# A change to a kernel

A Trainium2 kernel in Tile. Each change is traced through the code before it is run; then its result is given, and at the end why.

## The inputs

From the reference program:

~~~python
D_MODEL = 1024
BATCH = 1
SEQ = 1024
DEPTH = 1
MIX_WIDTH = D_MODEL
ATTN_WIDTH = MIX_WIDTH // 2
CONV_WIDTH = MIX_WIDTH - ATTN_WIDTH
HEAD_DIM = 64
N_HEADS = ATTN_WIDTH // HEAD_DIM
DILATED_PATTERNS = ((128, 1), (512, 4), (2048, 16))
CONV_KERNEL = 31
N_EXPERTS = 16
CAPACITY_FACTOR = 2
D_FF_EXPERT = 2816
ROPE_THETA = 10000.0
EPS = 1e-6
NEG_INF = -1e30
IN_COLS = 3 * ATTN_WIDTH + 2 * CONV_WIDTH
kernel_name = "hybrid_dilated_attn_conformer_ec_moe"
_drawn_inputs = setup_inputs
def setup_inputs(seed: int = 0) -> dict:
    key = jax.random.key(seed)
    ks = jax.random.split(key, 16)
    f32 = jnp.float32
    nrm = lambda k, shape, scale: jax.random.normal(k, shape, f32) * scale
    return {
        "x": jax.random.normal(ks[0], (BATCH, SEQ, D_MODEL), f32),
        "norm1_g": 1.0 + nrm(ks[1], (D_MODEL,), 0.02),
        "w_in": nrm(ks[2], (D_MODEL, IN_COLS), D_MODEL ** -0.5),
        "q_norm_g": 1.0 + nrm(ks[3], (HEAD_DIM,), 0.02),
        "k_norm_g": 1.0 + nrm(ks[4], (HEAD_DIM,), 0.02),
        "conv_dw_w": nrm(ks[5], (CONV_KERNEL, CONV_WIDTH), CONV_KERNEL ** -0.5),
        "conv_dw_b": nrm(ks[6], (CONV_WIDTH,), 0.01),
        "conv_ln_g": 1.0 + nrm(ks[7], (CONV_WIDTH,), 0.02),
        "conv_ln_b": nrm(ks[8], (CONV_WIDTH,), 0.01),
        "w_out": nrm(ks[9], (MIX_WIDTH, D_MODEL), MIX_WIDTH ** -0.5),
        "norm2_g": 1.0 + nrm(ks[10], (D_MODEL,), 0.02),
        "w_router": nrm(ks[11], (D_MODEL, N_EXPERTS), D_MODEL ** -0.5),
        "w1": nrm(ks[12], (N_EXPERTS, D_MODEL, D_FF_EXPERT), D_MODEL ** -0.5),
        "w3": nrm(ks[13], (N_EXPERTS, D_MODEL, D_FF_EXPERT), D_MODEL ** -0.5),
        "w2": nrm(ks[14], (N_EXPERTS, D_FF_EXPERT, D_MODEL), D_FF_EXPERT ** -0.5),
    }
def setup_inputs(seed=0):
    import zlib
    import numpy as np
    out = dict(_drawn_inputs(seed))
    spreads = {}
    factors = {'norm1_g': 4.393,
     'q_norm_g': 8.0,
     'k_norm_g': 8.0,
     'conv_dw_b': 5.033,
     'conv_ln_g': 4.456,
     'conv_ln_b': 8.0,
     'norm2_g': 3.995}
    for name, (base, spread) in spreads.items():
        noise = np.random.default_rng([zlib.crc32(name.encode()), seed]).standard_normal(out[name].shape)
        drawn = base * np.exp(spread * noise) if base else spread * noise
        out[name] = __import__('jax').numpy.asarray(drawn.astype(out[name].dtype))
    for name, factor in factors.items():
        out[name] = (out[name] * factor).astype(out[name].dtype)
    return out
~~~

## The kernel

This version passes the check below. Parts that the changes do not touch are left out, as marked.

~~~python
import itertools
import math
from collections import deque
from contextlib import ExitStack
from functools import partial
import numpy as np
import concourse.bass as bass
import concourse.tile as tile
from concourse import mybir
from concourse.masks import make_identity
F32 = mybir.dt.float32
F32R = mybir.dt.float32r
I32 = mybir.dt.int32
U32 = mybir.dt.uint32
BF16 = mybir.dt.bfloat16
AF = mybir.ActivationFunctionType
ALU = mybir.AluOpType
AX = mybir.AxisListType
P = 128
S = 1024
D = 1024
H = 8
HD = 64
NE = 16
CAP = 128
FF = 2816
EPS = 1e-6
NEG = -1.0e30
TAPS = 31
PADC = 15
VW = 128
NT = S // P
NTILE = 11
VTAPS = (13, 7)
GC = 0
LOADS = {1: 2, 4: 6}
FA, FQ, FV = (5, 6), ((7, 4, 1), (5, 4, 1)), (6, 6, 3, 0)
def build(ctx, tc, nc, I, out, dbg=None, stop=None):
    dbg = dbg or {}
    V, A, G, T = nc.vector, nc.scalar, nc.gpsimd, nc.tensor
    slots = ctx.enter_context(tc.tile_pool(name="slots", bufs=1))
    small = ctx.enter_context(tc.tile_pool(name="small", bufs=1))
    dram = ctx.enter_context(tc.tile_pool(name="dram", bufs=1, space=bass.MemoryType.DRAM))
    uid = [0]
    def nm(s):
        uid[0] += 1
        return f"{s}_{uid[0]}"
    def slot(i, shape, dt=F32, name="t"):
        return slots.tile([P] + list(shape), dt, tag=f"s{i}", name=nm(name))
    def wide(i, shape, dt=F32, name="b"):
        return slots.tile([P] + list(shape), dt, tag=f"b{i}", name=nm(name))
    def sm(shape, dt=F32, name="c", tag="", bufs=None):
        return small.tile(list(shape), dt, name=nm(name), tag=tag or nm(name), bufs=bufs)
    banks = {}
    def psS(name="S"):
        return banks["S"].tile([P, 2, 512], F32, tag="S", name=nm(name))
    def psA(name="A"):
        return banks["pool"].tile([P, 512], F32, tag="A", name=nm(name))
    def psB(name="B"):
        return banks["pool"].tile([P, 512], F32, tag="B", name=nm(name))
    def psC(name="C"):
        return banks["pool"].tile([P, 2, 512], F32, tag="C", name=nm(name))
    def psT(name="T"):
        return banks["pool"].tile([P, 512], F32, tag="T", name=nm(name))
    def psM(name="M"):
        return banks["pool"].tile([P, 512], F32, tag="M", name=nm(name))
    def psum_pool(name):
        return tc.tile_pool(name=name, bufs=2, space=bass.MemoryType.PSUM)
    def mm3(ps, xh, xl, wh, wl, start, stop_):
        T.matmul(ps, xh, wh, start=start, stop=False)
        T.matmul(ps, xh, wl, start=False, stop=False)
        T.matmul(ps, xl, wh, start=False, stop=stop_)
    def rsqrt(x, n, name):
        r = None
        for r in rsqrt_steps(x, n, name):
            pass
        return r
# ... lines 78 to 80 left out
        V.tensor_scalar(a.bitcast(I32), x.bitcast(I32), 1, None, op0=ALU.logical_shift_right)
# ... lines 82 to 101 left out
    def load_raw(src, s, name):
        r = slot(s, [2048], F32, name)
        nc.sync.dma_start(r, src)
        return r
    def split(raw, hi, lo):
        A.activation(hi, raw, AF.Copy)
        V.tensor_tensor(lo, raw, hi.bitcast(F32), op=ALU.subtract)
# ... lines 109 to 113 left out
    def router_weights():
        V.tensor_tensor(wrr, wrr, g2t[:, :, None].to_broadcast([P, 8, NE]), op=ALU.mult)
        split(wrr, wr[:, :, 0], wr[:, :, 1])
# ... lines 117 to 139 left out
    def split_ab(i):
        raw = raw_ab[i] if i in raw_ab else load_raw(I["w_ab"][i], 8 + i % 2, "rawab")
        wh = slot(10 + 2 * (i % 2), [2, 8, P], F32R, "wabh")
        wl = slot(11 + 2 * (i % 2), [2, 8, P], F32R, "wabl")
        rv = raw.rearrange("p (a j c) -> p a j c", a=2, j=8)
        for a in range(2):
            split(rv[:, a], wh[:, a], wl[:, a])
        return wh, wl
    hT = [slot(j, [2, 1024], F32R, "hT") for j in range(8)]
    def split_h(half):
        c = slice(512 * half, 512 * half + 512)
        for j in range(8):
            src = xr[j // 2][:, j % 2, c]
            A.activation(hT[j][:, 0, c], src, AF.Copy, scale=g1[:, j:j + 1])
            V.scalar_tensor_tensor(hT[j][:, 1, c], src, g1[:, j:j + 1], hT[j][:, 0, c].bitcast(F32),
                                   op0=ALU.mult, op1=ALU.subtract)
# ... lines 156 to 177 left out
        pt = (psC("rb") if half == 0 else pt)
# ... lines 179 to 181 left out
    UW = S + 2 * PADC
# ... lines 183 to 187 left out
    def tap(E, out, acc, i, k):
        uv = u2[i // 2][:, i % 2, k:k + S]
        if acc is None:
            E.tensor_scalar(out, uv, cw[:, i, k:k + 1], cw[:, i, TAPS:TAPS + 1] if k == 0 else 0.0,
                            op0=ALU.mult, op1=ALU.add)
        else:
            E.scalar_tensor_tensor(out, uv, cw[:, i, k:k + 1], acc, op0=ALU.mult, op1=ALU.add)
    def taps(i, n, np_):
        ps = psC("cv").rearrange("p a b -> p (a b)")
        acc = acc2[i // 2][:, i % 2]
        for k in range(n):
            to = ps if k < np_ else acc
            tap(V, to, to if k else None, i, k)
            if k + 1 == np_:
                A.activation(acc, ps, AF.Copy)
            yield
    def taps_pool(i, k0, out, tmp):
        for k in range(k0, TAPS):
            if k == k0:
                tap(G, out, None, i, k)
            else:
                tap(G, tmp, None, i, k)
                G.tensor_tensor(out, out, tmp, op=ALU.add)
    conv = iter(())
    def fill(n):
        for _ in range(n):
            next(conv, None)
    def load_pieces(c):
        return [load_raw(I["w_qkv"][c, jh], 8 + jh, "rawqkv").rearrange("p (j c) -> p j c", j=4) for jh in range(2)]
    def piece_hi(raw, i):
        w = slot(10 + i, [2, 2, 512], F32R, "wqkv")
        A.activation(w[:, 0], raw[i // 2][:, 2 * (i % 2):2 * (i % 2) + 2], AF.Copy)
        return w
    def piece_lo(raw, i, w):
        V.tensor_tensor(w[:, 1], raw[i // 2][:, 2 * (i % 2):2 * (i % 2) + 2], w[:, 0].bitcast(F32), op=ALU.subtract)
# ... lines 223 to 257 left out
    vs = dram.tile([S + P, H * VW], F32, name="vs")
# ... lines 259 to 271 left out
    def z_pair(ps, tp, w):
        for j in range(8):
            wj = w[j // 2]
            for k in range(2):
                tok = slice((2 * tp + k) * P, (2 * tp + k + 1) * P)
                mm3(ps[:, k], hT[j][:, 0, tok], hT[j][:, 1, tok], wj[:, 0, j % 2], wj[:, 1, j % 2], j == 0, j == 7)
# ... lines 278 to 280 left out
    def rotate(c, tp, yt, s2):
# ... lines 282 to 295 left out
        for h0, h1 in ((0, 32), (32, 0)):
            V.tensor_tensor(t2[:, :, :, h0:h0 + 32], y4[:, :, :, h1:h1 + 32],
                            rope[:, 2 * c + 1, tt, None, h0:h0 + 32].to_broadcast([P, 2, H, 32]), op=ALU.mult)
        yield
        V.tensor_tensor(y4, y4, rope[:, 2 * c, tt, None, :].to_broadcast([P, 2, H, HD]), op=ALU.mult)
        yield
        for i in range(2):
            V.tensor_tensor(qkb[i][:, :, tt, c].rearrange("p a k d -> p k a d"),
                            yt.rearrange("p k (a d) -> p k a d", a=4)[:, :, 2 * i:2 * i + 2],
                            t2.rearrange("p k (a e) d -> p k a (e d)", a=4)[:, :, 2 * i:2 * i + 2], op=ALU.add)
    def mix(steps, others):
        others = list(others)
        n = 0
        for _ in steps:
            n += 1
            while others and others[0][0] <= n:
                others.pop(0)[1]()
        for _, f in others:
            f()
    yt2 = slot(22, [2, 2, 512], F32, "yt")
    before = None
    for c in range(2):
        raw = load_pieces(c + 1)
        for tp in range(4):
# ... lines 320 to 324 left out
            yt = yt2[:, tp % 2]
            A.activation(yt, ps, AF.Copy)
            s2 = sm([P, 16], F32, "s2", tag="s2", bufs=2)
            yh = yt.rearrange("p k (h d) -> p (k h) d", d=HD)
# ... lines 329 to 337 left out
    QQ = slot(23, [2, 1024], F32R, "QQ")
    KK = [None, None]
    stg = [None, None]
    def stage(hp, which, halves, bank):
        if halves[0] == 0:
            stg[which] = slot(8 + which, [2, 1024], F32R, "stg")
        for i, half in enumerate(halves):
            for t in range(4):
                T.transpose(bank[i][:, t * P:(t + 1) * P], qkb[hp // 2][:, hp % 2, 4 * half + t, which], ident)
        for i, half in enumerate(halves):
            c = slice(512 * half, 512 * half + 512)
            A.activation(stg[which][:, 0, c], bank[i], AF.Copy)
            V.tensor_tensor(stg[which][:, 1, c], bank[i], stg[which][:, 0, c].bitcast(F32), op=ALU.subtract)
    def stage_half(hp, which, half):
        stage(hp, which, (half,), [psM("st")])
    def spread(k2, which):
        rows = slice(64 * k2, 64 * k2 + 64)
        for i in range(2):
            to = slice(64 * i, 64 * i + 64)
            if which == 0:
                nc.sync.dma_start(QQ[to, k2].bitcast(F32), stg[0][rows, i].bitcast(F32))
            else:
                nc.sync.dma_start(KK[k2][to].bitcast(F32), stg[1][rows].bitcast(F32))
    vst = slot(22, [2, H, 2, HD], F32R, "vst")
    for tp in range(4):
# ... lines 363 to 366 left out
        for k in range(2):
            t = 2 * tp + k
            pv = ps[:, k].rearrange("p (h d) -> p h d", d=HD)
            A.activation(vst[:, k, :, 0], pv, AF.Copy, scale=rx[:, t:t + 1])
        for k in range(2):
            t = 2 * tp + k
            pv = ps[:, k].rearrange("p (h d) -> p h d", d=HD)
            V.scalar_tensor_tensor(vst[:, k, :, 1], pv, rx[:, t:t + 1], vst[:, k, :, 0].bitcast(F32),
                                   op0=ALU.mult, op1=ALU.subtract)
            nc.sync.dma_start(vs[64 + t * P:64 + (t + 1) * P, :],
                              vst[:, k].bitcast(F32).rearrange("p h a d -> p (h a d)"))
        if tp < 2 and stop != "z":
            bank = psC("st")
            stage(0, tp, (0, 1), [bank[:, 0], bank[:, 1]])
# ... lines 381 to 388 left out
    def conv_sum():
        assert next(conv, None) is None
        G.tensor_tensor(acc2[1][:, 0], acc2[1][:, 0], spare, op=ALU.add)
    if stop == "z":
        fill(TAPS * 3)
# ... lines 394 to 407 left out
    OW = HD + 2
    KK = [slot(1 + i, [2, 1024], F32R, "KK") for i in range(2)]
    VA = slot(3, [2, 8, VW], F32R, "VA")
    VL = sm([P, 2, VW], F32R, "VL")
# ... lines 412 to 414 left out
    VB = slot(5, [2, 8, VW], F32R, "VB")
    SP = [slot(6 + i, [2, 4, 256], F32, "SP") for i in range(2)]
    PT = [slot(10 + i, [2, 4, 2, P], F32R, "pT") for i in range(2)]
    O = slot(12, [2, NT, 2, HD], F32, "O")
    OB = mo[:, 3 * 256:].rearrange("p (k t c) -> p k t c", k=2, c=OW)
    OBn = slot(13, [2, 2, NT, OW], F32, "ob")
    stat = sm([P, NT, 2, H], F32, "stat")
    obs = dram.tile([S, H * OW], F32, name="obs")
# ... lines 423 to 426 left out
    small_ops = deque()
    def drip(k=1):
        while k and small_ops:
            if next(small_ops[0], "end") == "end":
                small_ops.popleft()
            else:
                k -= 1
    def drain():
        while small_ops:
            drip()
    units = [(h, grp, q4) for h in range(H) for grp in (1, 0) for q4 in range(2)]
    NU = len(units)
    V.memset(SP[0][:, 1, 0, 0:64], 0.0)
    V.memset(SP[1][:, 1, 3, 192:256], 0.0)
    def load_v(h):
        k2 = h % 2
        for r in range(4):
            nc.sync.dma_start(VB[:, k2, 2 * r:2 * r + 2].bitcast(F32), vs_b[:, r, :, h * VW:(h + 1) * VW])
        nc.sync.dma_start(VA[:, k2].bitcast(F32), vs_a[:, 0:8, h * VW:(h + 1) * VW])
        nc.sync.dma_start(VL[:, k2].bitcast(F32), vs_a[:, 8, h * VW:(h + 1) * VW])
    def keys(b):
        lo, hi = max(0, b * P - 64), min(S, b * P + 192)
        off = lo - (b * P - 64)
        return lo, hi, slice(off, off + hi - lo)
    def scores(n):
        h, grp, q4 = units[n]
# ... lines 453 to 455 left out
        for i in range(4):
# ... lines 457 to 461 left out
            else:
# ... lines 463 to 465 left out
                kl = Kl.rearrange("p (t r) -> p r t", r=4)[:, r]
                c = slice(0, 256)
            T.matmul(ps[:, i, c], q, kh, start=True, stop=False)
            T.matmul(ps[:, i, c], q, kl, start=False, stop=True)
        return ps
    def stats(n):
        h, grp, q4 = units[n]
        t = slice(4 * q4, 4 * q4 + 4)
        return stat[:, t, :, h] if grp == 0 else OB[:, h % 2, t, HD:OW]
    def maxima(n, ps):
        h, grp, q4 = units[n]
        s, st = SP[n % 2][:, (n // 2) % 2], stats(n)
        for i in range(4):
            b = 4 * q4 + i
            c, mk = (keys(b)[2], masks[:, 0]) if grp == 0 else (slice(0, 256), masks[:, 1 + b % 2])
            V.tensor_tensor_reduce(s[:, i, c], ps[:, i, c], mk[:, c], scale=1.0, scalar=-3.0e38, op0=ALU.add,
                                   op1=ALU.max, accum_out=st[:, i, 0:1])
            drip()
        ng = sm([P, 4], F32, "ng", tag="ng", bufs=4)
        V.tensor_scalar(ng, st[:, :, 0], -1.0, None, op0=ALU.mult)
        return ng
    def exponentials(n, ng):
        h, grp, q4 = units[n]
        s, st = SP[n % 2][:, (n // 2) % 2], stats(n)
        for i in range(4):
            c = keys(4 * q4 + i)[2] if grp == 0 else slice(0, 256)
            A.activation(s[:, i, c], s[:, i, c], AF.Exp, bias=ng[:, i:i + 1], accum_out=st[:, i, 1:2])
    def turned(n):
        s, pt = SP[n % 2][:, (n // 2) % 2], PT[n % 2]
        tp = [psT("pp") for _ in range(2)]
        ph = [pt[:, 0, 2 * ii:2 * ii + 2].rearrange("p i c q -> p (i c q)") for ii in range(2)]
        for ii in range(2):
            for i in range(2):
                for c in range(2):
                    T.transpose(tp[ii][:, (2 * i + c) * P:(2 * i + c + 1) * P],
                                s[:, 2 * ii + i, c * P:(c + 1) * P], ident)
            A.activation(ph[ii], tp[ii], AF.Copy)
            V.tensor_tensor(pt[:, 1, 2 * ii:2 * ii + 2].rearrange("p i c q -> p (i c q)"), tp[ii],
                            ph[ii].bitcast(F32), op=ALU.subtract)
            drip()
    def products(n):
        h, grp, q4 = units[n]
        k2, pt = h % 2, PT[n % 2]
        po = psM("po").rearrange("p (i a d) -> p i a d", a=2, d=HD)
        for i in range(4):
            b = 4 * q4 + i
            for c in range(2):
# ... lines 513 to 516 left out
                T.matmul(po[:, i], pt[:, 0, i, c], v, start=(c == 0), stop=(c == 1))
                T.matmul(po[:, i, 0], pt[:, 1, i, c], v[:, 0:HD], start=False, stop=(c == 1), skip_group_check=True)
        return po
    def gathered(n, po):
        h, grp, q4 = units[n]
        t = slice(4 * q4, 4 * q4 + 4)
        dst = O[:, (h // 2) % 2, t, h % 2] if grp == 0 else OB[:, h % 2, t, 0:HD]
        A.activation(dst, po[:, :, 0], AF.Copy)
        V.tensor_tensor(dst, po[:, :, 1], dst, op=ALU.add)
        if grp == 1 and q4 == 1:
            hw = slice(h * OW, (h + 1) * OW)
            for r in range(4):
                nc.sync.dma_start(obs_v[:, r, :, hw], OB[:, h % 2, 2 * r:2 * r + 2])
            nc.sync.dma_start(OBn[:, (h // 2) % 2, h % 2], obs_n[:, :, hw])
    attnT = [None, None]
    def mixT(c, half):
        if c >= 4:
            x = convT[2 * half + c % 4 // 2][:, c % 2]
        else:
            if attnT[half] is None:
                attnT[half] = wide(half, [4, 2, 512], F32R, "attnT")
            x = attnT[half][:, c]
        return x[:, 0], x[:, 1]
    def join(hp, E):
        a_ = sm([P, 4, 2, NT], F32, "jn", tag="jn", bufs=2)
        A_ = stat[:, :, :, 2 * hp:2 * hp + 2].rearrange("p t a h -> p a h t")
        B_ = OBn[:, hp % 2, :, :, HD:OW].rearrange("p h t a -> p a h t")
        V.tensor_tensor(a_[:, 0], A_[:, 0], B_[:, 0], op=ALU.max)
        yield
        V.tensor_tensor(a_[:, 1], A_[:, 0], a_[:, 0], op=ALU.subtract)
        yield
        V.tensor_tensor(a_[:, 2], B_[:, 0], a_[:, 0], op=ALU.subtract)
        yield
        A.activation(a_[:, 1:3], a_[:, 1:3], AF.Exp)
        yield
        V.tensor_tensor(a_[:, 0], a_[:, 1], A_[:, 1], op=ALU.mult)
        yield
        V.tensor_tensor(a_[:, 3], a_[:, 2], B_[:, 1], op=ALU.mult)
        yield
        V.tensor_tensor(a_[:, 0], a_[:, 0], a_[:, 3], op=ALU.add)
        yield
        V.reciprocal(a_[:, 3], a_[:, 0])
        yield
        V.tensor_tensor(a_[:, 1], a_[:, 1], a_[:, 3], op=ALU.mult)
        yield
        V.tensor_tensor(a_[:, 2], a_[:, 2], a_[:, 3], op=ALU.mult)
        yield
        o = O[:, hp % 2].rearrange("p t h d -> p h t d")
        bn = OBn[:, hp % 2, :, :, 0:HD]
        E.tensor_tensor(o, o, a_[:, 1, :, :, None].to_broadcast([P, 2, NT, HD]), op=ALU.mult)
        E.tensor_tensor(bn, bn, a_[:, 2, :, :, None].to_broadcast([P, 2, NT, HD]), op=ALU.mult)
        E.tensor_tensor(o, o, bn, op=ALU.add)
    def attn_turned(hp, half):
        pt = psM("aT")
        for t in range(4):
            T.transpose(pt[:, t * P:(t + 1) * P], O[:, hp % 2, 4 * half + t].rearrange("p h d -> p (h d)"), ident)
        xh, xl = mixT(hp, half)
        A.activation(xh, pt, AF.Copy)
        V.tensor_tensor(xl, pt, xh.bitcast(F32), op=ALU.subtract)
    xn = [slot(18 + i, [4, 512], F32, "xn") for i in range(2)]
    bst, mv = sm([P, NT, 6], F32, "bst"), sm([P, NT, 2], F32, "mv")
    def conv_tokens(t):
        pt, x_ = psM("cn"), xn[t // 4][:, t % 4]
        for i in range(4):
            T.transpose(pt[:, i * P:(i + 1) * P], acc2[i // 2][:, i % 2, t * P:(t + 1) * P], ident)
        A.activation(x_, pt, AF.Copy)
        V.bn_stats(bst[:, t], x_)
        V.bn_aggr(mv[:, t], bst[:, t])
    def conv_norm(half):
        ve = sm([P, 4], F32, "ve", tag="ve", bufs=2)
        V.tensor_scalar(ve, mv[:, 4 * half:4 * half + 4, 1], 1.0, EPS, op0=ALU.mult, op1=ALU.add)
        yield
        r = None
        for r in rsqrt_steps(ve, 4, "rl"):
            yield
        nb = sm([P, 4], F32, "nb", tag="nb", bufs=2)
        V.tensor_tensor(nb, mv[:, 4 * half:4 * half + 4, 0], r, op=ALU.mult)
        yield
        V.tensor_scalar(nb, nb, -1.0, None, op0=ALU.mult)
        for t in range(4):
            x_ = xn[half][:, t]
            G.tensor_scalar(x_, x_, r[:, t:t + 1], nb[:, t:t + 1], op0=ALU.mult, op1=ALU.add)
    convT = [None] * 4
    cvs = [None]
    def conv_turned(i, half):
# ... lines 602 to 606 left out
        pt = psT("cb")
# ... lines 608 to 610 left out
        A.activation(th, pt, AF.Tanh, scale=lnh[:, i, 0:1], bias=lnh[:, i, 1:2])
        A.activation(cv, pt, AF.Identity, scale=lnh[:, i, 0:1], bias=lnh[:, i, 1:2])
        V.scalar_tensor_tensor(cv, th, 1.0, cv, op0=ALU.add, op1=ALU.mult)
    def conv_split(i, half):
        xh, xl = mixT(4 + i, half)
        A.activation(xh, cvs[0][:, 1], AF.Copy)
        V.tensor_tensor(xl, cvs[0][:, 1], xh.bitcast(F32), op=ALU.subtract)
    wo = {}
    def load_wo(u_, s_raw):
        wo[u_] = [load_raw(I["w_out"][u_], s_raw, "rawwo").rearrange("p (j c) -> p j c", j=2)]
    def split_wo(u_, jj, s_hi, s_lo, E):
        if jj == 0:
            wo[u_] = [slot(s_hi, [2, 1024], F32R, "woh"), slot(s_lo, [2, 1024], F32R, "wol")] + wo[u_]
        hi, lo, raw = wo[u_]
        A.activation(hi[:, jj], raw[:, jj], AF.Copy)
        E.tensor_tensor(lo[:, jj], raw[:, jj], hi[:, jj].bitcast(F32), op=ALU.subtract)
    extra = {}
    def later(f, *args):
        small_ops.append(f(*args))
    def at(n, f, *args):
        extra.setdefault(n, []).append((f, args))
    for hp in range(3):
        for i in range(4):
            at(max(8 * hp - 2 + i, i // 2), stage_half, hp + 1, i // 2, i % 2)
        at(8 * hp + 9, later, join, hp, G)
        for half in range(2):
            at((13, 18, 21, 22, 30, 31)[2 * hp + half], attn_turned, hp, half)
# ... lines 638 to 640 left out
    at(5, router_weights)
    at(19, later, conv_norm, 0)
    at(25, later, conv_norm, 1)
    at(2, load_wo, 0, 22)
    at(24, load_wo, 2, 22)
# ... lines 646 to 661 left out
    for n in range(NU + 1):
# ... lines 663 to 668 left out
        if n < NU:
            turned(n)
            ng = ng_next
        for f, args in extra.get(n, ()):
            f(*args)
        if n + 2 < NU:
            pss[n % 2] = scores(n + 2)
        h = n // 4
        if n % 4 == 1 and h + 2 < H:
            spread(h % 2, 0)
            spread(h % 2, 1)
        if n % 4 == 0 and 1 <= h < H - 1:
            load_v(h + 1)
        fill(1)
    for jj in range(2):
        split_wo(1, jj, 22, 2, G)
    later(join, 3, V)
    if stop == "attn":
        drain()
        for half in range(2):
            attn_turned(3, half)
        for i in range(4):
            conv_turned(i, 1)
            conv_split(i, 1)
    for nm_, c0 in (("attnT", 0), ("convT", 4)):
        if nm_ in dbg:
            for c in range(4):
                for half in range(2):
                    nc.sync.dma_start(dbg[nm_][:, c, 512 * half:512 * half + 512], mixT(c0 + c, half)[0].bitcast(F32))
    if stop == "attn":
        order2.close()
        pools.close()
        return
    pools.close()
    banks["pool"] = pools.enter_context(psum_pool("psw"))
    HW = D + NE
    misc = slot(4, [D + 2 * P + NT + 2 * NE + 5 * P], F32, "misc")
    g2 = misc[:, 0:D]
    nc.sync.dma_start(g2, I["g2"].partition_broadcast(P))
    cs = misc[:, D:D + 2 * P + NT + 2 * NE]
    nc.sync.dma_start(cs, I["places"])
    same_e, before_t, is_t, is_e, place = (
        cs[:, a:b] for a, b in ((0, P), (P, 2 * P), (2 * P, 2 * P + NT), (2 * P + NT, 2 * P + NT + NE),
                                (2 * P + NT + NE, 2 * P + NT + 2 * NE)))
    W, gt, eq, run, pos = (misc[:, D + 2 * P + NT + 2 * NE + i * P:][:, 0:P] for i in range(5))
    h2s = dram.tile([S, HW], F32, name="h2s")
    top = slot(13, [S + 3 * CAP], F32, "top")
    col = [P * (t + (t > 2) + (t > 4)) for t in range(NT)]
    best = [(slice(0, 3 * P), 3 * P), (slice(3 * P, 6 * P), 6 * P), (slice(6 * P, 10 * P), 10 * P)]
    afall = sm([P, NE, NT], F32, "afall")
    same_b = sm([P, P], BF16, "same_b")
    G.tensor_copy(same_b, same_e)
    def largest(i):
        cols, dst = best[i]
        for k in range(CAP // 8):
            m8 = top[:, dst + 8 * k:dst + 8 * k + 8]
            V.max(m8, top[:, cols])
            yield
            if k + 1 < CAP // 8:
                V.match_replace(top[:, cols], m8, top[:, cols], -1.0)
                yield
    out_v = out.rearrange("(t p) d -> p t d", p=P)
    ss2 = sm([P, 8], F32, "ss2")
    xt2 = slot(3, [2, 1024], F32, "xt2")
    h22 = slot(10, [2, HW], F32, "h22")
    h2T2 = [slot(11 + i, [2, 8, P], F32R, "h2T") for i in range(2)]
    ORDER = (4, 5, 6, 7, 0, 1, 2, 3)
    class Token:
        def __init__(self, t):
            self.t, self.xt, self.h2, self.h2T = t, xt2[:, t % 2], h22[:, t % 2], h2T2[t % 2]
            nc.sync.dma_start(self.xt, x_v[:, t])
            self.ps = [psA("wo"), psB("wo")]
        def product(self, k0, k1):
            half_t, tt = self.t // 4, self.t % 4
            tok = slice(tt * P, (tt + 1) * P)
            for k in range(k0, k1):
                half, i, a = k // 24, k % 24 // 3, k % 3
                c = ORDER[i]
                wh, wl = wo[c // 2][:2]
                xh, xl = mixT(c, half_t)
                n_ = slice(512 * half, 512 * half + 512)
                w_ = wl[:, c % 2, n_] if a == 1 else wh[:, c % 2, n_]
                T.matmul(self.ps[half], (xl if a == 2 else xh)[:, tok], w_, start=i == 0 and a == 0,
                         stop=i == 7 and a == 2)
        def residual(self, half):
            n_ = slice(512 * half, 512 * half + 512)
            V.tensor_tensor(self.xt[:, n_], self.ps[half], self.xt[:, n_], op=ALU.add)
            if half:
                nc.sync.dma_start(out_v[:, self.t], self.xt)
                A.activation(self.h2[:, 0:D], self.xt, AF.Square, accum_out=ss2[:, self.t:self.t + 1])
        def turned(self, q):
            pt = psT("hT2")
            for j in range(4):
                T.transpose(pt[:, j * P:(j + 1) * P], self.xt[:, (4 * q + j) * P:(4 * q + j + 1) * P], ident)
            hh = self.h2T[:, 0, 4 * q:4 * q + 4].rearrange("p j t -> p (j t)")
            A.activation(hh, pt, AF.Copy)
            V.tensor_tensor(self.h2T[:, 1, 4 * q:4 * q + 4].rearrange("p j t -> p (j t)"), pt, hh.bitcast(F32),
                            op=ALU.subtract)
        def norm(self):
            ms2 = sm([P, 1], F32, "ms2", tag="ms2", bufs=2)
            V.tensor_scalar(ms2, ss2[:, self.t:self.t + 1], 1.0 / D, EPS, op0=ALU.mult, op1=ALU.add)
            for n, self.r in enumerate(rsqrt_steps(ms2, 1, "rh")):
                drip(n % 2)
        def scaled(self):
            A.activation(self.h2[:, 0:D], self.xt, AF.Copy, scale=self.r)
            G.tensor_tensor(self.h2[:, 0:D], self.h2[:, 0:D], g2, op=ALU.mult)
        def router(self):
            pr = psM("pr")
            for j in range(8):
                w_ = wr[:, j].rearrange("p a e -> p (a e)")
                T.matmul(pr[0:2 * NE, 0:P], w_, self.h2T[:, 0, j], start=(j == 0), stop=False)
                T.matmul(pr[0:2 * NE, 0:P], w_, self.h2T[:, 1, j], start=False, stop=(j == 7))
            self.lT = sm([2 * NE, P], F32, "lT", tag="lT", bufs=2)
            A.activation(self.lT, pr[0:2 * NE, 0:P], AF.Copy)
        def softmax(self):
            pl = psM("pl")
            T.transpose(pl[:, 0:2 * NE], self.lT, ident[0:2 * NE, 0:2 * NE])
            lg = sm([P, NE], F32, "lg", tag="lg", bufs=2)
            sc = sm([P, 4], F32, "rsc", tag="rsc", bufs=2)
            af = sm([P, NE], F32, "af", tag="af", bufs=2)
            self.afr = sm([P, NE, NT], F32, "afr", tag="afr", bufs=2)
            V.tensor_copy(lg, pl[:, 0:NE])
            drip()
            V.tensor_tensor(lg, pl[:, NE:2 * NE], lg, op=ALU.add)
            V.tensor_reduce(sc[:, 0:1], lg, axis=AX.X, op=ALU.max)
            V.tensor_scalar(sc[:, 1:2], sc[:, 0:1], self.r, -1.0, op0=ALU.mult, op1=ALU.mult)
            A.activation(af, lg, AF.Exp, scale=self.r, bias=sc[:, 1:2], accum_out=sc[:, 2:3])
            drip()
            V.reciprocal(sc[:, 3:4], sc[:, 2:3])
            V.tensor_scalar(self.afr, af[:, :, None].to_broadcast([P, NE, NT]), sc[:, 3:4], None, op0=ALU.mult)
            G.tensor_copy(afall[:, :, self.t], self.afr[:, :, 0])
            self.scaled()
            G.tensor_copy(self.h2[:, D:HW], self.afr[:, :, 0])
            nc.sync.dma_start(h2s[self.t * P:(self.t + 1) * P, :], self.h2)
        def spread(self):
            pa = psM("pa")
            T.transpose(pa[:, 0:P], self.afr.rearrange("p e g -> p (e g)"), ident)
            A.activation(top[:, col[self.t]:col[self.t] + P], pa[:, 0:P], AF.Copy)
    XT = (0, 11)
    HL = [(9, 22), (1, 18), (23, 2)]
    RAW = ["b1", 20, 21, "b2", "b3", 6, 7, 3, 10, 19, 5, "b0", 4]
    FIRST = [19, 5, "b0", "b1", 20, 21, "b2", "b3", 6, 7, 11, 3, 10, 19, 5, "b0", 4]
    nexp = NE if stop is None else 0 if stop == "route" else int(stop[1:])
    stream = []
    for e in range(nexp):
        for c in range(7):
            if c < 6:
                n_up = 2 if c < 5 else 1
                stream += [("w1", e, 2 * c + k) for k in range(n_up)] + [("w3", e, 2 * c + k) for k in range(n_up)]
            p_ = c - 1 if c else None
            if p_ is None and e:
                stream.append(("w2", e - 1, 10))
            elif p_ is not None and p_ < 5:
                stream += [("w2", e, 2 * p_), ("w2", e, 2 * p_ + 1)]
    if nexp:
        stream.append(("w2", nexp - 1, 10))
    raws, parts, wides = {}, {}, {}
    def load_to(n):
        for i in range(len(raws), min(n, len(stream))):
            nme, e, k = stream[i]
            s_ = FIRST[i] if i < len(FIRST) else RAW[(i - len(FIRST)) % len(RAW)]
            if isinstance(s_, str):
                a, b = int(s_[1:]) // 2, int(s_[1:]) % 2
                if i < len(FIRST) and not b and a not in wides:
                    wides[a] = wide(a, [2, 2048], F32, "raww")
                raws[i] = wides[a][:, b]
                nc.sync.dma_start(raws[i], I[nme][e, k])
            else:
                raws[i] = load_raw(I[nme][e, k], s_, "rw")
    def split_weight(i, E):
        a, b = HL[i % len(HL)]
        wh = slot(a, [2048], F32R, "wh")
        wl = slot(b, [2048], F32R, "wl")
        for hf in range(2):
            c = slice(1024 * hf, 1024 * hf + 1024)
            A.activation(wh[:, c], raws[i][:, c], AF.Copy)
            E.tensor_tensor(wl[:, c], raws[i][:, c], wh[:, c].bitcast(F32), op=ALU.subtract)
        parts[i] = wh, wl
    used = [0]
    def weight(key):
        i = used[0]
        used[0] += 1
        assert stream[i] == key
        load_to(i + 1)
        if i not in parts:
            split_weight(i, V)
        return parts.pop(i)
    conv_next = [partial(f, i, 1) for i in range(4) for f in (conv_turned, conv_split)]
    prev = Token(0)
    prev.product(0, 21)
    drain()
    prev.product(24, 45)
    attn_turned(3, 0)
    prev.product(21, 24)
    prev.residual(0)
    prev.product(45, 48)
    prev.turned(0)
    for t in range(1, NT + 1):
        cur = Token(t) if t < NT else None
        mm = cur.product if cur else (lambda a, b: None)
        prev.residual(1)
        mm(0, 8)
        prev.turned(1)
        prev.norm()
        drip(2)
        mm(8, 14)
        if conv_next and t > 1:
            conv_next.pop(0)()
        mm(14, 18)
        prev.router()
        if conv_next and t > 1:
            conv_next.pop(0)()
        mm(18, 23)
        prev.softmax()
        mm(23, 24)
        if cur:
            cur.residual(0)
        drip(4)
        mm(24, 32)
        if t == 1:
            attn_turned(3, 1)
        elif conv_next:
            conv_next.pop(0)()
        mm(32, 40)
        if t > 1 and conv_next:
            conv_next.pop(0)()
        if cur:
            cur.turned(0)
        drip(2)
        mm(40, 43)
        prev.spread()
        mm(43, 48)
        drip(3)
        if t - 1 in (2, 4):
            later(largest, 0 if t == 3 else 1)
        if t in LOADS:
            load_to(LOADS[t])
        prev = cur
    pw = psM("pw")
    T.transpose(pw[:, 0:P], afall.rearrange("p e t -> p (e t)"), ident)
    A.activation(W, pw[:, 0:P], AF.Copy)
    load_to(len(FIRST) - 4)
    for i in range(min(3, len(stream))):
        split_weight(i, G)
    later(largest, 2)
    drain()
    order2.close()
    pools.close()
    banks["pool"] = pools.enter_context(psum_pool("psp"))
    least = top[:, best[2][1] + CAP - 1:best[2][1] + CAP]
    cnt = sm([P, 2], F32, "cnt")
    V.tensor_scalar(gt, W, least, None, op0=ALU.is_gt)
    V.tensor_scalar(eq, W, least, None, op0=ALU.is_equal)
    V.tensor_reduce(cnt[:, 0:1], gt, axis=AX.X, op=ALU.add)
    V.tensor_reduce(cnt[:, 1:2], eq, axis=AX.X, op=ALU.add)
    pc = psM("pc")
    T.matmul(pc[:, 0:1], same_e, cnt[:, 0:1], start=True, stop=True)
    T.matmul(pc[:, 1:2], before_t, cnt[:, 1:2], start=True, stop=True)
    room = sm([P, 2], F32, "room")
    V.tensor_copy(room[:, 1:2], pc[:, 1:2])
    V.tensor_scalar(room[:, 0:1], pc[:, 0:1], -1.0, float(CAP), op0=ALU.mult, op1=ALU.add)
    V.tensor_tensor_scan(run, eq, eq, room[:, 1:2], op0=ALU.add, op1=ALU.bypass)
    V.scalar_tensor_tensor(eq, run, room[:, 0:1], eq, op0=ALU.is_le, op1=ALU.mult)
    V.tensor_tensor(gt, gt, eq, op=ALU.add)
    V.tensor_reduce(cnt[:, 0:1], gt, axis=AX.X, op=ALU.add)
    pc = psM("pc")
    T.matmul(pc[:, 0:1], before_t, cnt[:, 0:1], start=True, stop=True)
    V.tensor_copy(room[:, 1:2], pc[:, 0:1])
    V.tensor_tensor_scan(run, gt, gt, room[:, 1:2], op0=ALU.add, op1=ALU.bypass)
    V.tensor_tensor(pos, run, gt, op=ALU.mult)
    X = slot(12, [NT, P], BF16, "X")
    rows = psC("rows")
    for half in range(2):
        h4 = slice(4 * half, 4 * half + 4)
        V.tensor_tensor(X[:, h4], pos[:, None, :].to_broadcast([P, 4, P]),
                        is_t[:, h4, None].to_broadcast([P, 4, P]), op=ALU.mult)
        T.matmul(rows[:, half], same_b, X[:, h4].rearrange("p t k -> p (t k)"), start=True, stop=True)
    found = sm([P, 2, 8], U32, "found")
    for k in range(2):
        V.max_index(found[:, k], place[:, 8 * k:8 * k + 8], rows.rearrange("p a b -> p (a b)"))
    ff = sm([P, 16], F32, "ff")
    V.tensor_copy(ff, found.rearrange("p a b -> p (a b)"))
    fm = sm([P, NT, 16], F32, "fm")
    V.tensor_tensor(fm, ff[:, None, :].to_broadcast([P, NT, 16]), is_t[:, :, None].to_broadcast([P, NT, 16]),
                    op=ALU.mult)
    pg = psM("pg")
    T.matmul(pg[:, 0:NE], fm.rearrange("p g s -> p (g s)"), is_e, start=True, stop=True)
    idx = sm([P, NE], I32, "idx")
    V.tensor_copy(idx, pg[:, 0:NE])
    gate = sm([P, NE], F32, "gate")
    load_to(len(FIRST))
    if "idx" in dbg:
        nc.sync.dma_start(dbg["idx"], idx)
    pools.close()
    if stop == "route":
        return
    banks["pool"] = pools.enter_context(psum_pool("psm"))
    xy = slot(8, [HW + D], F32, "xy")
    hts = slot(12, [2, 2, 4, P], F32R, "hts")
    sg2 = slot(13, [2, 512], F32, "sg2")
    def gather(e):
        xe = xy[:, 0:HW]
        G.indirect_dma_start(out=xe, out_offset=None, in_=h2s[:, :],
                             in_offset=bass.IndirectOffsetOnAxis(ap=idx[:, e:e + 1], axis=0))
        return xe
    def transposed(e, xe):
        xT = slot(XT[e % 2], [2, 8, P], F32R, "xTe")
        for q in range(2):
            pt = psT("xeT")
            for j in range(4):
                T.transpose(pt[:, j * P:(j + 1) * P], xe[:, (4 * q + j) * P:(4 * q + j + 1) * P], ident)
            hh = xT[:, 0, 4 * q:4 * q + 4].rearrange("p j t -> p (j t)")
            A.activation(hh, pt, AF.Copy)
            V.tensor_tensor(xT[:, 1, 4 * q:4 * q + 4].rearrange("p j t -> p (j t)"), pt, hh.bitcast(F32),
                            op=ALU.subtract)
        G.tensor_copy(gate[:, e:e + 1], xe[:, D + e:D + e + 1])
        return xT
    def width(c):
        return 512 if c < 5 else 256
    def up(ps, nme, e, c, xT):
        w = width(c)
        for jh in range(2 if c < 5 else 1):
            wh, wl = weight((nme, e, 2 * c + jh))
            nj = 2048 // w
            for jj in range(nj):
                j = nj * jh + jj
                n_ = slice(jj * w, (jj + 1) * w)
                mm3(ps[:, 0:w], xT[:, 0, j], xT[:, 1, j], wh[:, n_], wl[:, n_], j == 0, j == 7)
    def h_turned(h, c):
        w = width(c)
        pt = psT("hT")
        for k in range(w // P):
            T.transpose(pt[:, k * P:(k + 1) * P], h[:, k * P:(k + 1) * P], ident)
        hT_ = hts[:, (c % 2)]
        hh = hT_[:, 0, 0:w // P].rearrange("p j t -> p (j t)")
        A.activation(hh, pt[:, 0:w], AF.Copy)
        V.tensor_tensor(hT_[:, 1, 0:w // P].rearrange("p j t -> p (j t)"), pt[:, 0:w], hh.bitcast(F32),
                        op=ALU.subtract)
        return hT_
    def down(py, hT_, e, c):
        for kk in range(0, width(c) // P, 2):
            u_ = 2 * c + kk // 2
            wh, wl = weight(("w2", e, u_))
            for k in range(2):
                f = 2 * u_ + k
                for half in range(2):
                    n_ = slice(k * 1024 + half * 512, k * 1024 + half * 512 + 512)
                    mm3(py[half], hT_[:, 0, kk + k], hT_[:, 1, kk + k], wh[:, n_], wl[:, n_],
                        f == 0, f == FF // P - 1)
    def store(py, e):
        ys = xy[:, HW:HW + D]
        for half in range(2):
            V.tensor_scalar(ys[:, 512 * half:512 * half + 512], py[half], gate[:, e:e + 1], None, op0=ALU.mult)
        G.indirect_dma_start(out=out[:, :], out_offset=bass.IndirectOffsetOnAxis(ap=idx[:, e:e + 1], axis=0),
                             in_=ys, in_offset=None, compute_op=ALU.add)
    xT = transposed(0, gather(0))
    ctx.enter_context(tc.manual_schedule(engines={mybir.EngineType.PE}))
    pend = None
    for e in range(nexp):
        py = [psM("y"), psM("y")]
        for c in range(6):
            w = width(c)
            pa, pb = psA("w1"), psB("w3")
            up(pa, "w1", e, c, xT)
            if pend is not None:
                hT_ = h_turned(*pend[:2])
            sg = sg2[:, c % 2]
            A.activation(sg[:, 0:w], pa[:, 0:w], AF.Silu)
            up(pb, "w3", e, c, xT)
            V.tensor_tensor(sg[:, 0:w], pb[:, 0:w], sg[:, 0:w], op=ALU.mult)
            if pend is not None:
                _, pc, ppy, pe = pend
                down(ppy, hT_, pe, pc)
                if pc == 5:
                    store(ppy, pe)
            pend = (sg, c, py, e)
            if c == GC and e + 1 < nexp:
                xe = gather(e + 1)
            if c == 4 and e + 1 < nexp:
                xT_next = transposed(e + 1, xe)
        if e + 1 < nexp:
            xT = xT_next
    sg, c, py, e = pend
# ... lines 1052 to 1054 left out
def layouts(inputs):
    f = {k: np.asarray(v) for k, v in inputs.items()}
    c = np.ascontiguousarray
    L = {}
# ... lines 1059 to 1088 left out
    L["places"] = np.concatenate([
        same, same & (t[:, None] < t[None, :]), t[:, None] == np.arange(NT), e[:, None] == np.arange(NE),
        16 * t[:, None] + np.arange(1, 17)], axis=1).astype(np.float32)
    p, k = np.arange(P)[:, None], np.arange(256)[None, :]
    m = np.full((P, 3, 256), NEG, np.float32)
    m[:, 0][np.abs(p + 64 - k) <= 64] = 0.0
    for b2 in range(2):
        t = p + b2 * P
        cnt = (np.abs(t - k) <= 64).astype(int) + ((t % 4) == (k % 4)).astype(int)
        m[:, 1 + b2][cnt == 1] = 0.0
        m[:, 1 + b2][cnt == 2] = math.log(2.0)
    L["masks"] = m
    return L
def kernel(**inputs):
# ... lines 1103 to 1105 left out
    L = layouts(inputs)
    aps, arrays = {}, {}
    for k, a in L.items():
        arrays[f"in_{k}"] = a
        aps[k] = nc.dram_tensor(f"in_{k}", a.shape, mybir.dt.from_np(a.dtype), kind="ExternalInput").ap()
    out = nc.dram_tensor("out_0_dram", (1, S, D), F32, kind="ExternalOutput").ap()
# ... lines 1112 to 1117 left out
~~~

## The check

Each version is built for the chip and then run in the instruction-level simulator with its race detector on. The run must end, and the outputs must be finite and agree with the reference within bounds. A version can fail by a data race, a semaphore race, a deadlock, NaN or inf, wrong values, a read of memory that it has not written, or a refusal by the build. The simulator fills memory that was never written with NaN and refuses most reads of bytes that still belong to an earlier tile. Tile gives a tile its slot at its first write; tiles of one tag take their slots in the order in which the code first writes them, while other ready work may be reordered; a deadlock over slots is found when the kernel is built.

## Change 1, to the kernel above

~~~diff
--- before.py
+++ after.py
@@ -710,27 +710,42 @@
     same_e, before_t, is_t, is_e, place = (
         cs[:, a:b] for a, b in ((0, P), (P, 2 * P), (2 * P, 2 * P + NT), (2 * P + NT, 2 * P + NT + NE),
                                 (2 * P + NT + NE, 2 * P + NT + 2 * NE)))
-    W, gt, eq, run, pos = (misc[:, D + 2 * P + NT + 2 * NE + i * P:][:, 0:P] for i in range(5))
+    W, gt, eq = (misc[:, D + 2 * P + NT + 2 * NE + i * P:][:, 0:P] for i in range(3))
+    run = misc[:, D + 5 * P + NT + 2 * NE:].rearrange("p (a k) -> p a k", a=2)
     h2s = dram.tile([S, HW], F32, name="h2s")
-    top = slot(13, [S + 3 * CAP], F32, "top")
-    col = [P * (t + (t > 2) + (t > 4)) for t in range(NT)]
-    best = [(slice(0, 3 * P), 3 * P), (slice(3 * P, 6 * P), 6 * P), (slice(6 * P, 10 * P), 10 * P)]
+    top = slot(13, [S + 6 * CAP], F32, "top")
+    best = [top[:, S + i * CAP:S + (i + 1) * CAP] for i in range(4)]
+    both = [top[:, S + (4 + i) * CAP:S + (5 + i) * CAP] for i in range(2)]
     afall = sm([P, NE, NT], F32, "afall")
     same_b = sm([P, P], BF16, "same_b")
     G.tensor_copy(same_b, same_e)
     def largest(i):
-        cols, dst = best[i]
+        c = top[:, 2 * P * i:2 * P * (i + 1)]
         for k in range(CAP // 8):
-            m8 = top[:, dst + 8 * k:dst + 8 * k + 8]
-            V.max(m8, top[:, cols])
+            m8 = best[i][:, 8 * k:8 * k + 8]
+            V.max(m8, c)
             yield
             if k + 1 < CAP // 8:
-                V.match_replace(top[:, cols], m8, top[:, cols], -1.0)
+                V.match_replace(c, m8, c, -1.0)
                 yield
+    def join_best(a, b):
+        x, y = both
+        V.tensor_tensor(x, a, b[:, ::-1], op=ALU.max)
+        yield
+        for k in range(7):
+            d = CAP >> (k + 1)
+            to = a if k == 6 else y
+            v, w = (z.rearrange("p (n h d) -> p n h d", h=2, d=d) for z in (x, to))
+            V.tensor_tensor(w[:, :, 0], v[:, :, 0], v[:, :, 1], op=ALU.max)
+            yield
+            V.tensor_tensor(w[:, :, 1], v[:, :, 0], v[:, :, 1], op=ALU.min)
+            yield
+            x, y = to, x
     out_v = out.rearrange("(t p) d -> p t d", p=P)
     ss2 = sm([P, 8], F32, "ss2")
     xt2 = slot(3, [2, 1024], F32, "xt2")
     h22 = slot(10, [2, HW], F32, "h22")
+    xf = misc[:, D + 2 * P + NT + 2 * NE:][:, 0:512]
     h2T2 = [slot(11 + i, [2, 8, P], F32R, "h2T") for i in range(2)]
     ORDER = (4, 5, 6, 7, 0, 1, 2, 3)
     class Token:
@@ -760,10 +775,13 @@
             pt = psT("hT2")
             for j in range(4):
                 T.transpose(pt[:, j * P:(j + 1) * P], self.xt[:, (4 * q + j) * P:(4 * q + j + 1) * P], ident)
-            hh = self.h2T[:, 0, 4 * q:4 * q + 4].rearrange("p j t -> p (j t)")
+            hh, hl = (self.h2T[:, i, 4 * q:4 * q + 4].rearrange("p j t -> p (j t)") for i in range(2))
             A.activation(hh, pt, AF.Copy)
-            V.tensor_tensor(self.h2T[:, 1, 4 * q:4 * q + 4].rearrange("p j t -> p (j t)"), pt, hh.bitcast(F32),
-                            op=ALU.subtract)
+            if self.t == NT - 1:
+                V.tensor_tensor(hl, pt, hh.bitcast(F32), op=ALU.subtract)
+            else:
+                A.activation(xf, pt, AF.Copy)
+                G.tensor_tensor(hl, xf, hh.bitcast(F32), op=ALU.subtract)
         def norm(self):
             ms2 = sm([P, 1], F32, "ms2", tag="ms2", bufs=2)
             V.tensor_scalar(ms2, ss2[:, self.t:self.t + 1], 1.0 / D, EPS, op0=ALU.mult, op1=ALU.add)
@@ -803,7 +821,7 @@
         def spread(self):
             pa = psM("pa")
             T.transpose(pa[:, 0:P], self.afr.rearrange("p e g -> p (e g)"), ident)
-            A.activation(top[:, col[self.t]:col[self.t] + P], pa[:, 0:P], AF.Copy)
+            A.activation(top[:, self.t * P:(self.t + 1) * P], pa[:, 0:P], AF.Copy)
     XT = (0, 11)
     HL = [(9, 22), (1, 18), (23, 2)]
     RAW = ["b1", 20, 21, "b2", "b3", 6, 7, 3, 10, 19, 5, "b0", 4]
@@ -867,40 +885,39 @@
         cur = Token(t) if t < NT else None
         mm = cur.product if cur else (lambda a, b: None)
         prev.residual(1)
-        mm(0, 8)
+        mm(0, 11)
         prev.turned(1)
+        drip(1)
         prev.norm()
-        drip(2)
-        mm(8, 14)
-        if conv_next and t > 1:
+        mm(11, 22)
+        if conv_next:
             conv_next.pop(0)()
-        mm(14, 18)
         prev.router()
-        if conv_next and t > 1:
-            conv_next.pop(0)()
-        mm(18, 23)
-        prev.softmax()
-        mm(23, 24)
+        mm(22, 24)
         if cur:
             cur.residual(0)
-        drip(4)
-        mm(24, 32)
+        mm(24, 27)
+        if conv_next:
+            conv_next.pop(0)()
+        prev.softmax()
+        mm(27, 36)
+        drip(5)
+        if cur:
+            cur.turned(0)
         if t == 1:
             attn_turned(3, 1)
         elif conv_next:
             conv_next.pop(0)()
-        mm(32, 40)
-        if t > 1 and conv_next:
-            conv_next.pop(0)()
-        if cur:
-            cur.turned(0)
-        drip(2)
-        mm(40, 43)
+        mm(36, 42)
         prev.spread()
-        mm(43, 48)
-        drip(3)
-        if t - 1 in (2, 4):
-            later(largest, 0 if t == 3 else 1)
+        drip(6)
+        mm(42, 48)
+        if t - 1 in (1, 3, 5):
+            later(largest, t // 2 - 1)
+        if t - 1 == 3:
+            later(join_best, best[0], best[1])
+        if t - 1 == 5:
+            later(join_best, best[0], best[2])
         if t in LOADS:
             load_to(LOADS[t])
         prev = cur
@@ -910,32 +927,36 @@
     load_to(len(FIRST) - 4)
     for i in range(min(3, len(stream))):
         split_weight(i, G)
-    later(largest, 2)
+    drain()
+    later(largest, 3)
     drain()
     order2.close()
     pools.close()
     banks["pool"] = pools.enter_context(psum_pool("psp"))
-    least = top[:, best[2][1] + CAP - 1:best[2][1] + CAP]
-    cnt = sm([P, 2], F32, "cnt")
+    least = sm([P, 1], F32, "least")
+    V.tensor_tensor(both[0], best[0], best[3][:, ::-1], op=ALU.max)
+    V.tensor_reduce(least, both[0], axis=AX.X, op=ALU.min)
     V.tensor_scalar(gt, W, least, None, op0=ALU.is_gt)
     V.tensor_scalar(eq, W, least, None, op0=ALU.is_equal)
-    V.tensor_reduce(cnt[:, 0:1], gt, axis=AX.X, op=ALU.add)
-    V.tensor_reduce(cnt[:, 1:2], eq, axis=AX.X, op=ALU.add)
+    zero = sm([P, 1], F32, "zero")
+    G.memset(zero, 0.0)
+    V.tensor_tensor_scan(run[:, 0], gt, gt, zero, op0=ALU.add, op1=ALU.bypass)
+    V.tensor_tensor_scan(run[:, 1], eq, eq, zero, op0=ALU.add, op1=ALU.bypass)
+    cnt = sm([P, 2], F32, "cnt")
+    V.tensor_copy(cnt, run[:, :, P - 1])
     pc = psM("pc")
-    T.matmul(pc[:, 0:1], same_e, cnt[:, 0:1], start=True, stop=True)
-    T.matmul(pc[:, 1:2], before_t, cnt[:, 1:2], start=True, stop=True)
-    room = sm([P, 2], F32, "room")
-    V.tensor_copy(room[:, 1:2], pc[:, 1:2])
-    V.tensor_scalar(room[:, 0:1], pc[:, 0:1], -1.0, float(CAP), op0=ALU.mult, op1=ALU.add)
-    V.tensor_tensor_scan(run, eq, eq, room[:, 1:2], op0=ALU.add, op1=ALU.bypass)
-    V.scalar_tensor_tensor(eq, run, room[:, 0:1], eq, op0=ALU.is_le, op1=ALU.mult)
+    T.matmul(pc[:, 0:2], before_t, cnt, start=True, stop=True)
+    T.matmul(pc[:, 2:3], same_e, cnt[:, 0:1], start=True, stop=True)
+    room = sm([P, 4], F32, "room")
+    V.tensor_copy(room[:, 0:2], pc[:, 0:2])
+    V.tensor_scalar(room[:, 2:3], pc[:, 2:3], -1.0, float(CAP), op0=ALU.mult, op1=ALU.add)
+    V.tensor_tensor(room[:, 3:4], room[:, 2:3], room[:, 1:2], op=ALU.subtract)
+    V.scalar_tensor_tensor(eq, run[:, 1], room[:, 3:4], eq, op0=ALU.is_le, op1=ALU.mult)
     V.tensor_tensor(gt, gt, eq, op=ALU.add)
-    V.tensor_reduce(cnt[:, 0:1], gt, axis=AX.X, op=ALU.add)
-    pc = psM("pc")
-    T.matmul(pc[:, 0:1], before_t, cnt[:, 0:1], start=True, stop=True)
-    V.tensor_copy(room[:, 1:2], pc[:, 0:1])
-    V.tensor_tensor_scan(run, gt, gt, room[:, 1:2], op0=ALU.add, op1=ALU.bypass)
-    V.tensor_tensor(pos, run, gt, op=ALU.mult)
+    V.tensor_scalar(run[:, 1], run[:, 1], room[:, 1:2], room[:, 2:3], op0=ALU.add, op1=ALU.min)
+    V.scalar_tensor_tensor(run[:, 0], run[:, 0], room[:, 0:1], run[:, 1], op0=ALU.add, op1=ALU.add)
+    pos = eq
+    V.tensor_tensor(pos, run[:, 0], gt, op=ALU.mult)
     X = slot(12, [NT, P], BF16, "X")
     rows = psC("rows")
     for half in range(2):
~~~

### Trace

1. Hunks in order.
- `misc` views: `W, gt, eq` stay, `run` becomes [P,2,128], and the separate `pos` view goes.
- `top` (tag s13) grows to S+6*CAP with `best` and `both` views. `largest` works on pairs of tokens, and `join_best` is new.
- `xf` is a 512-column view of `misc`. `Token.turned` moves the low-part subtract to G, except for token 7.
- `spread` writes plain columns `t*P`.
- The token loop gets new `mm` cuts, `conv_next` pops, `drip` counts and a new place for `cur.turned(0)`.
- The tail drains, runs `largest(3)`, and computes `least`, `cnt`, `room` and `pos` differently (psp tag M; new sm tiles `least` and `zero`).

2. Columns of `misc`. The width is D+2P+NT+2NE+5P. With base = D+2P+NT+2NE, `W` is base+0..127, `gt` +128..255, `eq` +256..383. `run` starts at D+5P+NT+2NE = base+384 and runs to the end, 256 columns, so `a=2` gives k=128. `xf` is base+0..511 and overlaps `W`, `gt`, `eq` and `run[:,0]`. Does any of those hold live data while `xf` is used? `W` is first written by `A.activation(W, pw[:, 0:P], AF.Copy)` after the token loop, and the last `xf` use is token 6's `turned(1)` at t=7. `g2` and `cs` lie below base. The overlap is between dead and live uses of one tile, so Tile's access history orders them.

3. `top`. 1024+768 = 1792 floats. Tag s13 already holds `OBn`, 2*2*8*66 = 2112 floats, so the tag does not grow. `best[i]` covers 1024+128i for i=0..3; `both` covers 1536..1663 and 1664..1791. No view overlaps another or the 1024 token columns.

4. `largest(i)`. It reads columns 256i..256i+255, which are tokens 2i and 2i+1. Calls queue at t=2, 4, 6 with i = t//2-1 = 0, 1, 2, each after `prev.spread()` of token t-1 = 1, 3, 5. `largest(3)` queues after the loop, when token 7 was spread at t=8. Sixteen rounds of 8 fill all 128 columns of `best[i]`, so no `best` byte is read unwritten. `small_ops` is first-in first-out, so `join_best(best[0], best[1])` runs after `largest(1)`, and the second join after `largest(2)`.

5. `join_best` by hand. `max(a, b[:, ::-1])` of two descending lists keeps the upper 128 as a bitonic list in `both[0]`.
- k=0: d=64, n=1, read `both[0]`, write `both[1]`.
- k=1: d=32, n=2, back to `both[0]`.
- k=5: d=2, writes `both[0]`.
- k=6: d=1, reads `both[0]`, writes `a` = `best[0]`.
No stage writes its source, both halves are written before the next read, and the larger goes in half 0, so `best[0]` ends descending.

Is a step of -1 legal on the engine? The Trainium skill's VectorE page lists a step of ±1 among access patterns, and its SBUF page measured backward steps in reads. How the builder slices `::-1` is not printed; that remains a small doubt.

6. `turned`. `A.activation(xf, pt, AF.Copy)` moves PSUM to SBUF, then G reads `xf` and `hh` and writes `hl`, all SBUF. The Trainium skill's PSUM page bars GpSimd from PSUM; neither G operand is there. All three are [P,512] fp32-sized. An fp32 copy keeps the value, so the low part is unchanged. One `xf` serves successive calls, whose write-after-read Tile orders.

7. `mm` cuts: 0-11, 11-22, 22-24, 24-27, 27-36, 36-42, 42-48 cover 0..47 once. `cur.residual(0)` follows 24, where bank A's group stops, and `cur.turned(0)` follows `residual(0)`.

8. `conv_next` has 8 entries. At t=1 two are popped (the third place goes to `attn_turned(3, 1)`), at t=2 three, at t=3 three: 8 in all. Token 4 first reads `convT[2]` at t=4, `mm(0, 11)`, so every piece is written earlier in code. Each `conv_split` still follows its own `conv_turned` before the next one. The slots allocated in `conv_turned` are left out, so their earlier release at t=1 cannot be checked.

9. Slot 12 at t=1. Formerly `attn_turned(3, 1)` came before `cur.turned(0)`; now after. `h2T2[1]` has tag s12, and so has `O`, which `attn_turned(3, 1)` still reads. Does the first write of `h2T2[1]` wait on something behind it?
- `A.activation(hh, pt, AF.Copy)` must wait for `O`'s release, that is, for the four transposes of `attn_turned(3, 1)`.
- On PE, between `turned(0)`'s transposes and those four, nothing is issued. Suppose PE is held in written order (where `order2` is opened is left out): `turned(0)`'s transposes write only psT and read `xt`, so they do not need slot 12.
- The four transposes need an M slot. The two prior M tiles are `pr`, freed by the ACT copy to `lT`, and `pl`, freed by V reads in `softmax`. All of these come earlier in code than `hh`.
- psT for `turned(0)` needs an older T tile. Prior ones are `prev.turned(1)` and `cb`, both evacuated earlier on ACT and, for `cb`, in printed lines that do not touch slot 12.
So PE reaches the transposes, `O` is released, and then `hh` goes. Even with ACT in written order, `hh` waits on PE only, and PE does not wait on `hh`. No cycle closes, and `hh` cannot overwrite `O` early since the slot is granted after release.

10. `softmax` later in the loop. `self.r` comes from `norm()`, and `self.lT` from `router()`; both precede it. `prev.spread()` uses `self.afr` from `softmax`, still earlier. psw uses tags A, B, T, M with 2 banks each, exactly 8. In psp, M takes 2 and C takes 4.

11. `least`. The minimum of `max(best[0][i], best[3][127-i])` is the 128th largest of the union. `both[0]` is fully written by that max, after the final `drain()`.

12. Ranks.
- `zero` is written by `G.memset` before both scans. The scans give inclusive counts, and column P-1 of each gives the totals in `cnt`.
- `pc[:, 0:2]` holds the counts in earlier tiles, `pc[:, 2:3]` the expert's total above `least`. Both matmuls start in one bank; by the skill's PSUM page a start clears bits, not data, so the first result stays readable.
- room2 = CAP - total is at least 1. Ties are kept where run_eq <= room2 - room1, the same test as run_eq + earlier ties <= room2.
- `run[:, 1]` becomes min(run_eq + room1, room2), the ties accepted so far. Adding run_gt + room0 gives the inclusive rank of a chosen token, 1..128, as the old scan did.
- `pos = eq` is overwritten only after `gt` took `eq` in. The two pointer scalars are both fp32, and the in-place operations are elementwise with identical patterns.

Example: 126 above, three ties, the first in an earlier tile: room2=2, room1=1, room3=1. The first local tie is kept and the second refused; 128 tokens result.

13. Weighing. Values, layouts and queue order agree with the old selection. The riskiest new access is the write of `h2T2[1]` into tag s12 ahead, in code, of `O`'s last read; it is closed by `turned(0)`'s transposes needing only psT and `xt`, so PE goes on to the transposes of `attn_turned(3, 1)`. Remaining doubts are the unseen `conv_turned` slots and the builder's `::-1`. The forecast is a pass; failing that, a slot deadlock is the likeliest.

Verdict before the run: it passes the check (chance of passing: 77 in 100).

### Result

The version passed the check.

## Why change 1 passed

A near version read memory that it had not written, or went out of bounds:

~~~text
RuntimeError: Attempt to read data for sbuf tensor convT_588_4637 (id: 366) accessed memory that's potentially conflicting with
  - SP_290_2011 (line 49, 
~~~

From that version to this one:

~~~diff
--- before.py
+++ after.py
@@ -891,5 +891,5 @@
         prev.norm()
         mm(11, 22)
-        if conv_next and t > 1:
+        if conv_next:
             conv_next.pop(0)()
         prev.router()
@@ -898,5 +898,5 @@
             cur.residual(0)
         mm(24, 27)
-        if conv_next and t > 1:
+        if conv_next:
             conv_next.pop(0)()
         prev.softmax()
~~~

The easiest place to break is the delivery of the second half's `convT` pieces. `conv_next` holds 8 entries, a `conv_turned` and a `conv_split` for each of four `i`. Token 4 is the first with `half_t` = 1, and its `mm(0, 11)` at t=4 reads c = 4, 5, 6, 7 through `ORDER`, so all 8 must be popped by the end of t=3.

The old loop had four popping places, all active at t=2 and t=3: 4+4 = 8. The new loop has three. With `if conv_next:` the two early places also pop at t=1, while the third runs `attn_turned(3, 1)`: 2+3+3 = 8.

The near version kept `t > 1` on those two places: 0+3+3 = 6. `conv_turned(3, 1)` and `conv_split(3, 1)` then came at t=4, after `mm(11, 22)` and `mm(24, 27)`. But k = 9 and 10 of `mm(0, 11)` give i = 3, c = 7, and read `convT[3][:, 1]`. The message names a `convT` tile whose bytes conflict with `SP`; likely that half of the tile, still holding `SP` bytes. The tile's allocation is left out.

The deciding rule, that most reads of bytes still belonging to an earlier tile are refused, comes from the check's description; the counts come from the code.

The trace in hindsight. The forecast was right. Step 8 decided it: 2+3+3 = 8 pops before token 4's `mm(0, 11)`, exactly the line the near version broke. 

Step 13 ranked the tag s12 write of `h2T2[1]` as riskiest; the near version's failure shows that the pop count was the tighter margin. Step 8 left the slots in `conv_turned` unchecked because the lines are left out, and step 5 left the builder's handling of `::-1` open. The pass settles both for the build and the simulator, and also that the s12 order of step 9 builds without a deadlock; it settles nothing about the chip.

To carry over. When a loop loses places that pop queued producer work, recount the pops per trip and check that every entry is popped before the first trip whose reads need its output, down to the last piece that trip's first call reads.
